# A change to a kernel

A Trainium2 kernel in raw Bass. Each change is traced through the code before it is run; then its result is given, and at the end why.

## The inputs

From the reference program:

~~~python
D_MODEL = 1024
BATCH = 1
SEQ = 512
DEPTH = 1
S5_GROUPS = 16
S5_GROUP_DIM = 16
S5_WIDTH = S5_GROUPS * S5_GROUP_DIM
S5_STATE = 64
S5_DT_MIN = 1e-3
S5_DT_MAX = 1e-1
MLSTM_HEADS = 4
MLSTM_HEAD_DIM = 96
MLSTM_WIDTH = MLSTM_HEADS * MLSTM_HEAD_DIM
MLSTM_CHUNK = 128
CONV_WIDTH = 4
FOX_HEADS = 6
FOX_HEAD_DIM = 64
FOX_WIDTH = FOX_HEADS * FOX_HEAD_DIM
FOX_BLOCK = 128
N_BRANCHES = 3
FFN_HIDDEN = -(-8 * D_MODEL // (3 * 256)) * 256
EPS = 1e-6
IN_SIZES = (S5_WIDTH,
            MLSTM_WIDTH,
            MLSTM_WIDTH,
            MLSTM_WIDTH,
            MLSTM_HEADS,
            MLSTM_HEADS,
            FOX_WIDTH,
            FOX_WIDTH,
            FOX_WIDTH,
            FOX_HEADS,
            N_BRANCHES * D_MODEL)
N_IN = S5_WIDTH + 3 * MLSTM_WIDTH + 2 * MLSTM_HEADS + 3 * FOX_WIDTH + FOX_HEADS + N_BRANCHES * D_MODEL
kernel_name = 'hybrid_s5_mlstm_fox_adaln'
~~~

The reference program's inputs, by name, type and shape:

~~~text
x: float32 [1, 512, 1024]
c: float32 [1, 1024]
mod_w: float32 [1, 1024, 6144]
mod_b: float32 [1, 6144]
norm1_g: float32 [1, 1024]
norm2_g: float32 [1, 1024]
w_in: float32 [1, 1024, 5646]
b_in: float32 [1, 5646]
s5_a_re: float32 [1, 16, 64]
s5_a_im: float32 [1, 16, 64]
s5_log_dt: float32 [1, 16]
s5_b_re: float32 [1, 16, 64, 16]
s5_b_im: float32 [1, 16, 64, 16]
s5_c_re: float32 [1, 16, 16, 64]
s5_c_im: float32 [1, 16, 16, 64]
s5_d: float32 [1, 256]
s5_w_glu: float32 [1, 256, 256]
mlstm_conv_w: float32 [1, 4, 384]
mlstm_conv_b: float32 [1, 384]
mlstm_wq: float32 [1, 4, 96, 96]
mlstm_wk: float32 [1, 4, 96, 96]
mlstm_norm_g: float32 [1, 384]
w_up_s5: float32 [1, 256, 1024]
w_up_mlstm: float32 [1, 384, 1024]
w_up_fox: float32 [1, 384, 1024]
w_out: float32 [1, 1024, 1024]
ffn_w1: float32 [1, 1024, 2816]
ffn_w3: float32 [1, 1024, 2816]
ffn_w2: float32 [1, 2816, 1024]
final_g: float32 [1024]
~~~

## The kernel

This version passes the check below. Parts that the changes do not touch are left out, as marked.

~~~python
import math
from contextlib import ExitStack
import concourse.bass as bass
from concourse import mybir
F32 = mybir.dt.float32
F32R = mybir.dt.float32r
I32 = mybir.dt.int32
ALU = mybir.AluOpType
ACT = mybir.ActivationFunctionType
AX = mybir.AxisListType
P = 128
D = 1024
KB = D // P
L = 512
NT = L // P
# ... lines 16 to 19 left out
NS5 = S5W // GD * NST // P
MH, MD = 4, 96
MW = MH * MD
FH, FD = 6, 64
# ... lines 24 to 38 left out
A_CHUNKS = ([("f", 0)] + [("u", i) for i in range(2)] + [("mqk", i) for i in range(3)]
# ... lines 40 to 42 left out
NA = len(A_CHUNKS)
COL0 = {"u": 0, "mqk": OFF_MQK, "mv": OFF_MQK + MW, "mo": OFF_MQK + 2 * MW,
        "fq": OFF_FQ, "fk": OFF_FQ + FW, "fv": OFF_FQ + 2 * FW, "g": OFF_G}
V_N1, V_N2, V_MOD, V_BIN, V_CW, V_CB, V_NG, V_D = 0, 8, 16, 64, 108, 120, 123, 126
VB = {"u": 0, "mqk": 2, "mv": 5, "mo": 8, "fq": 11, "fk": 14, "fv": 17, "g": 20}
S_UP = NA
S_OUT = S_UP + KB
# ... lines 50 to 54 left out
PJ = [0, 512, 896, 1152]
def bcast(ap, n):
    return ap.unsqueeze(2).broadcast_to([ap.shape[0], ap.shape[1], n])
def build(nc, x, c, mod_w, mod_b, norm1_g, norm2_g, w_in, b_in, a_re, a_im, log_dt, b_re, b_im,
# ... lines 59 to 61 left out
    with es:
        base = (nc.sbuf_base + 127) // 128 * 128
        KiB = 1024
        def at(name, shape, dt, kib):
            return nc.alloc_sbuf_tensor_at(name, shape, dt, offset=base + int(kib * KiB))
        def sem(name):
            return es.enter_context(nc.semaphore(name))
# ... lines 69 to 78 left out
        ones = sm("ones", [P])
        vec = sm("vec", [P])
        s5c = sm("s5c", [P])
        modc = sm("modc", [48])
        gs1 = sm("gs1", [KB])
        gs2 = sm("gs2", [KB])
        cf = sm("cf", [KB])
# ... lines 86 to 131 left out
        X = 131
# ... lines 133 to 146 left out
        Z = X + 29.5
# ... lines 148 to 152 left out
        kf = at("kf", [P, 3, L], F32, Z + 30.125)
        fz = at("fz", [36, L], F32, Z + 30.125)
        rt = at("rt", [36, L], F32, Z + 32.125)
        lf = at("lf", [10, L], F32, Z + 34.125)
        modB = at("modB", [P, 2, KB, 512], F32, Z)
        fcum = at("fcum", [10, L], F32, Z + 36.125)
        rows1 = at("rows1", [P, P], F32, Z + 36.125)
        rows2 = at("rows2", [P, P], F32, Z + 36.625)
        negm = at("negm", [MH, L], F32, Z + 38.125)
        bsrc = at("bsrc", [P, 2, NS5, GD], F32, Z + 38.125)
        bbar = at("bbar", [P, 2, NS5 * GD], F32, Z + 39.125)
        nft = at("nft", [42, 2, L], F32R, Z + 40.125)
        negr = at("negr", [36, L], F32R, Z + 42.125)
        tmpc = at("tmpc", [P, L], F32, Z + 40.125)
# ... lines 167 to 173 stand in the diff
        ym_lo = at("ym_lo", [P, 3, L], F32R, X + 6)
        ys_hi = at("ys_hi", [P, 2, L], F32R, X + 13.5)
# ... lines 176 to 183 stand in the diff
        mt = [at("mt0", [P, 3, L], F32, 115), at("mt1", [P, 3, L], F32, X)]
        sq = at("sq", [P, 2, L], F32, 115)
# ... lines 186 to 193 left out
        aa = at("aa", [P, 2, L], F32, 163)
        sq2 = at("sq2", [P, 2, L], F32, 159)
# ... lines 196 to 203 stand in the diff
        s_const = sem("constants_ready")
        s_zero = sem("zeroed_for_dma")
# ... lines 206 to 215 left out
        w_mm = sem("w_chunk_multiplied")
# ... lines 217 to 221 left out
        s_modp = sem("mod_first_summed_pool")
        s_modd = sem("mod_first_summed_dve")
# ... lines 224 to 236 stand in the diff
        s_xn = sem("x_normalised")
# ... lines 238 to 258 left out
        s_ymm = sem("s5_y_accumulated")
# ... lines 260 to 277 left out
        s_mqkc = sem("mlstm_qk_copied")
        s_ms = sem("mlstm_scores")
        s_md = sem("mlstm_decay_arguments")
        s_me = sem("mlstm_decays")
        s_mp = sem("mlstm_weighted")
# ... lines 283 to 289 left out
        s_hm = sem("mlstm_out")
# ... lines 291 to 297 left out
        s_fo = sem("fox_normalised")
        s_fot = sem("fox_out_transposed")
# ... lines 300 to 306 stand in the diff
        s_up = sem("w_up_gated")
# ... lines 308 to 316 left out
        s_gs2 = sem("scale2_ready")
        s_x1g = sem("x1_scaled")
        s_rb = sem("rstd_broadcast")
        s_h2 = sem("x1_over_rms")
# ... lines 321 to 334 left out
        def win_cols(kind, i):
            c0 = COL0[kind] + P * i
# ... lines 337 to 348 left out
        for s in range(S_F1):
            count[s % 4] += 16 * (3 if s == 0 or S_UP <= s < S_OUT else 1)
# ... lines 351 to 356 left out
        S5_AT = [3 + 2 * i for i in range(NS5)]
        MQK_AT = [18 + 3 * h for h in range(MH)]
        FOX_AT = 31
# ... lines 360 to 368 stand in the diff
        @block.sync
        def _(sp_):
# ... lines 371 to 378 left out
            def first_mod(j, c0=0, n=512):
                sp_.dma_start((modA, modB)[j // 2][:, j % 2, :, c0:c0 + n],
                              mod_w[:, 512 * j + c0:512 * j + c0 + n].rearrange("(k p) n -> p k n", p=P)
                              ).then_inc(s_mod0[j + (c0 > 0)], 16)
# ... lines 383 to 392 left out
            for c0, n, at0 in ((OFF_MF, MH, 0), (OFF_FF, FH, MH), (OFF_MI, MH, 32)):
                sp_.dma_start(raw[:, 0, :, at0:at0 + n],
                              w_in[:, c0:c0 + n].rearrange("(k p) n -> p k n", p=P)).then_inc(w_loaded[0], 16)
# ... lines 396 to 400 left out
            for c0, n, at0 in ((OFF_MF, MH, 0), (OFF_FF, FH, MH), (OFF_MI, MH, 32)):
                sp_.dma_start(fbias[at0:at0 + n, :], b_in[c0:c0 + n].rearrange("(n a) -> n a", a=1)
# ... lines 403 to 406 left out
            for q, src in enumerate((wq, wk)):
                for e, (h, _, p0, p1, d0) in enumerate(HEAD_PARTS):
                    sp_.dma_start(wqk[p0:p1, 6 * q + e, :], src[h, d0:d0 + p1 - p0, :]).then_inc(s_small, 16)
# ... lines 410 to 415 stand in the diff
                if e < KB:
# ... lines 417 to 423 left out
                                  ).then_inc(w_loaded[s % 4], 16)
# ... lines 425 to 444 stand in the diff
                    s = S_F1 + u
                    sp_.wait_ge(w_mm, s - 3 + i * 4)
# ... lines 447 to 450 left out
            with sp_.Fori(0, 2) as i:
                for u in range(12):
                    s = S_F2 + u
                    n, piece = divmod(u, 3)
                    sp_.wait_ge(w_mm, s - 3 + i * 12)
# ... lines 456 to 465 left out
        def _(pool):
            nc.gpsimd.memset(ident[:], 0.0).then_inc(s_const, 1)
            nc.gpsimd.memset(negmask[:], 0.0).then_inc(s_const, 1)
            nc.gpsimd.memset(ones[:], 1.0).then_inc(s_const, 1)
# ... lines 470 to 478 left out
            T, TS = nc.gpsimd.tensor_tensor, nc.gpsimd.tensor_scalar
            pool.wait_ge(s_cf, 1)
            for i, (w, loaded) in enumerate(((modA[:, 0], s_mod0[0]), (modB[:, 1, :, 0:256], s_mod0[3]))):
                pool.wait_ge(loaded, 16)
                T(w, w, bcast(cf[:], w.shape[2]), ALU.mult).then_inc(s_modp, 1)
                for n, half in enumerate((4, 2, 1)):
                    pool.wait_ge(s_modp, 4 * i + n + 1)
                    T(w[:, 0:half], w[:, 0:half], w[:, half:2 * half], ALU.add).then_inc(s_modp, 1)
# ... lines 487 to 517 left out
            for h in range(MH):
                for j in range(NT):
                    pool.wait_ge(s_mp, NT * h + j + 1)
                    dst = pm[:, PJ[j]:PJ[j] + P]
# ... lines 522 to 532 stand in the diff
                    b = n % 2
                    T(mt[b][:, 0], mt[b][:, 0], mt[b][:, 1], ALU.add).then_inc(s_sum, 1)
                    pool.wait_ge(s_sum, 2 * n + 1)
                    T(mt[b][:, 0], mt[b][:, 0], mt[b][:, 2], ALU.add).then_inc(s_sum, 1)
                n = e - 11
                if n >= 1:
                    pool.wait_ge(s_sq, n + 1)
                    if n == 1:
                        T(sqa[:], sq[:, 0], sq[:, 1], ALU.add).then_inc(s_sqa, 1)
                    else:
                        pool.wait_ge(s_sqa, n - 1)
                        T(sqa[:], sqa[:], sq[:, n % 2], ALU.add).then_inc(s_sqa, 1)
# ... lines 545 to 568 stand in the diff
                if n == 1:
                    T(sqa2[:], sq2[:, 0], sq2[:, 1], ALU.add).then_inc(s_sqa, 1)
                else:
                    pool.wait_ge(s_sqa, KB - 3 + n)
                    T(sqa2[:], sqa2[:], sq2[:, n % 2], ALU.add).then_inc(s_sqa, 1)
        @block.scalar
        def _(act):
            steps = [0]
            def link(ins):
                steps[0] += 1
                ins.then_inc(act_step, 1)
                act.wait_ge(act_step, steps[0])
# ... lines 581 to 584 left out
            A(cf[:], s5c[:, 96:104], ACT.Silu).then_inc(s_cf, 1)
# ... lines 586 to 591 left out
            A(rstd[:], ssq[:], ACT.Sqrt, bias=epst[:, 0:1], scale=1.0 / D).then_inc(s_std, 1)
            act.wait_ge(s_scal, 1)
            A(sp[:, SN], sp[:, TH], ACT.Sin).then_inc(s_trig, 1)
            A(sp[:, SH], sp[:, TH], ACT.Sin, scale=0.5).then_inc(s_trig, 1)
            def table(i):
# ... lines 597 to 600 left out
                A(tab_s[:, i], tab_c[:, i], ACT.Sin, scale=TURN).then_inc(s_tab, 1)
                link(A(tab_c[:, i], tab_c[:, i], ACT.Abs))
                A(tab_c[:, i], tab_c[:, i], ACT.Sin, bias=halfpi[:, 0:1], scale=-TURN).then_inc(s_tab, 1)
            def hi(s):
                act.wait_ge(w_loaded[s % 4], SLOT_LOADS[s])
                if s >= 3:
                    act.wait_ge(w_mm, s - 2)
                A(whi[:, s % 3], raw[:, s % 4], ACT.Copy).then_inc(w_hi, 1)
            def evac(s):
                kind, i = A_CHUNKS[s]
                src = ps[s % 2]
                act.wait_ge(w_mm, s + 1)
# ... lines 613 to 618 left out
                if kind in ("u", "mqk", "fk"):
                    dst = {"u": y5, "mqk": mqk, "fk": kf}[kind]
                    A(dst[:, i], src[:], ACT.Identity, bias=b).then_inc(s_evac, 1)
# ... lines 622 to 626 left out
                elif kind == "mo":
                    act.wait_ge(s_halfb, 4)
                    A(mo[:, i], src[:], ACT.Tanh, bias=hb[:, 24 + i:25 + i], scale=0.5).then_inc(s_evac, 1)
                elif kind == "fq":
                    act.wait_ge(s_pad, 4)
                    A(qpad[0:FD, 2 * i, :], src[0:FD, :], ACT.Identity, bias=bq8[0:FD, i:i + 1],
                      scale=FD ** -0.5)
                    A(qpad[FD:P, 2 * i + 1, :], src[FD:P, :], ACT.Identity,
                      bias=bq8[FD:P, i:i + 1], scale=FD ** -0.5).then_inc(s_evac, 1)
# ... lines 636 to 641 stand in the diff
            def v_copy(v):
                act.wait_ge(s_vt, v + 1)
                src = ps[6][:].rearrange("p (t n) -> p t n", n=P)
                if v >= 3:
                    A(vf[:, :, (v - 3) * P:(v - 2) * P], src, ACT.Copy).then_inc(s_vc, 1)
# ... lines 647 to 650 left out
                for c0, c1 in zip(cuts, cuts[1:]):
                    h, d0 = divmod(c0, MD)
                    ins = A(vm[:, :, h, d0:d0 + c1 - c0], src[:, :, c0 - v * P:c1 - v * P], ACT.Copy)
                ins.then_inc(s_vc, 1)
            def fox_copy(n):
                t, h = divmod(n, FH)
# ... lines 657 to 659 left out
                A(pt[:, n % 2, 0:P * (t + 1)], ps[5][:, 0:P * (t + 1)], ACT.Copy).then_inc(s_fc, 1)
            def fox_exp(n):
                t, h = divmod(n, FH)
# ... lines 663 to 668 stand in the diff
            def fox_hi(t):
                act.wait_ge(s_foc, t + 1)
                A(yf_hi[:, :, t * P:(t + 1) * P], fox[:, :, t * P:(t + 1) * P], ACT.Copy).then_inc(s_yhi, 1)
            def row_copy(n):
                act.wait_ge(s_mrow, n + 1)
                w = 512 >> n
                A(modrow[:, n, 0:w], ps[4 + n][0:1, 0:w], ACT.Copy).then_inc(s_mrowc, 1)
            for k in range(KB):
                act.wait_ge(s_xt, k + 1)
                A(xnT[:, k], ps[k % 4][:], ACT.Copy).then_inc(s_xnc, 1)
# ... lines 679 to 683 left out
            act.wait_ge(s_modc, 2)
            for k in range(KB):
                b, g = modc[:, k:k + 1], gs1[:, k:k + 1]
                if k % 2:
                    if k >= 3:
                        act.wait_ge(s_hlo, k - 1)
                    A(hs[:, 1], xnT[:, k], ACT.Identity, bias=b, scale=g).then_inc(s_hs, 1)
                A(h_hi[:, k], xnT[:, k], ACT.Identity, bias=b, scale=g).then_inc(s_hhi, 1)
            hi(2)
            for t in range(1, S_F1):
# ... lines 694 to 705 left out
                if t - 3 in S5_AT:
# ... lines 707 to 713 left out
                    A(bu[:, 1], ps[4][:], ACT.Copy).then_inc(s_buc, 1)
# ... lines 715 to 717 left out
                if t in (10, 12, 14):
# ... lines 719 to 722 left out
                    A(ctmp[:], cx[:, ci], ACT.Tanh, scale=0.5).then_inc(s_convt, 1)
# ... lines 724 to 727 left out
                for h in range(MH):
                    a = MQK_AT[h]
                    if t == a + 3:
# ... lines 731 to 733 left out
                        else:
                            act.wait_ge(s_bu, NS5)
                        A(qr[:, h % 2, :], ps[2][0:MD, :], ACT.Copy, scale=0.5).then_inc(s_mqkc, 1)
                        A(kr[:, h % 2, :], ps[5][0:MD, :], ACT.Copy, scale=0.5 * MD ** -0.5).then_inc(s_mqkc, 1)
                    if t == a + 5:
                        for j in range(NT):
                            w = pm[:, PJ[j]:PJ[j] + L - P * j]
                            act.wait_ge(s_md, NT * h + j + 1)
                            A(w, w, ACT.Exp).then_inc(s_me, 1)
                for i in range(2):
                    if t == 33 + 2 * i:
                        act.wait_ge(s_glu, i + 1)
                        act.wait_ge(s_ymm, NS5)
                        A(pb[:, i], ps[(2, 7)[i]][:], ACT.Tanh, scale=0.5).then_inc(s_glut, 1)
                if t == 36:
                    act.wait_ge(s_mvar, 1)
                    A(mrms[:], mrms[:], ACT.Sqrt, bias=epst[:, 0:1], scale=1.0 / MD).then_inc(s_mstd, 1)
                if t == 38:
                    act.wait_ge(s_y5, 2)
                    act.wait_ge(s_ms, NT * MH)
                    for i in range(2):
                        A(ys_hi[:, i], y5[:, i], ACT.Copy, scale=0.5).then_inc(s_yhi, 1)
                if t == 42:
                    act.wait_ge(s_hm, 3)
                    for i in range(3):
                        A(ym_hi[:, i], hm[:, i], ACT.Identity, scale=ngh[:, i:i + 1]).then_inc(s_yhi, 1)
# ... lines 760 to 768 left out
                if t == NA + 1:
                    fox_hi(0)
                    fox_hi(1)
                if t == NA + 2:
                    fox_hi(2)
                    fox_hi(3)
                n = t - S_UP - 4
                if 0 <= n < KB:
                    act.wait_ge(s_x2t, n + 1)
                    A(xT[:, n], ps[6][:], ACT.Copy).then_inc(s_x2c, 1)
                n = t - S_UP - 3
# ... lines 780 to 795 stand in the diff
                    if n >= 2:
                        act.wait_ge(s_sqa, max(1, n - 2))
                    A(sq[:, n % 2], xT[:, n], ACT.Square).then_inc(s_sq, 1)
            def scaled(n):
                A(x1g[:, n], xT[:, n], ACT.Copy, scale=gs2[:, n:n + 1]).then_inc(s_x1g, 1)
            act.wait_ge(s_gs2, 1)
            act.wait_ge(s_x2t, KB)
            A(warm[:], epst[:], ACT.Sqrt)
            for n in range(S_F1 - 3 - S_OUT):
                scaled(n)
            for n in range(S_F1 - 3 - S_OUT, KB):
# ... lines 807 to 811 left out
            A(rstd[:], ps[6][:, 0:NT], ACT.Sqrt, bias=epst[:, 0:1], scale=1.0 / D).then_inc(s_std, 1)
            act.wait_ge(w_mm, S_F1)
            for s in range(S_F1, S_F1 + 2):
                act.wait_ge(w_loaded[s % 4], SLOT_LOADS[s])
                A(whi4[:, s % 4], raw[:, s % 4], ACT.Copy).then_inc(w_hi, 1)
            for k in range(KB):
                b = modc[:, 24 + k:25 + k]
                act.wait_ge(s_h2, k + 1)
# ... lines 820 to 822 left out
            for s in range(S_F1 + 2, S_F1 + 4):
                act.wait_ge(w_loaded[s % 4], SLOT_LOADS[s])
                A(whi4[:, s % 4], raw[:, s % 4], ACT.Copy).then_inc(w_hi, 1)
            def silu_pair(i, u):
                n = i * 2 + u
                act.wait_ge(w_mm, n * 2 + (S_F1 + 1))
                A(sil[:, u], ps[2 * u][:], ACT.Silu).then_inc(s_sil, 1)
                act.wait_ge(s_act, n + 3)
                A(a_hi[:, bass.ds(n, 1), :].rearrange("p a b -> p (a b)"), aa[:, u], ACT.Copy).then_inc(s_ahi, 1)
            with act.Fori(0, NF // 2 - 1) as i:
                for u in range(2):
                    silu_pair(i, u)
                    for w in range(2):
                        s = S_F1 + 4 + 2 * u + w
                        act.wait_ge(w_loaded[s % 4], SLOT_LOADS[s] + i * 16)
                        act.wait_ge(w_mm, i * 4 + (s - 3))
                        A(whi4[:, s % 4], raw[:, s % 4], ACT.Copy).then_inc(w_hi, 1)
            def hi_w2(q):
# ... lines 841 to 843 left out
                act.wait_ge(w_mm, s - 3)
                A(whi4[:, s % 4, 0:nk], raw[:, s % 4, 0:nk], ACT.Copy).then_inc(w_hi, 1)
# ... lines 846 to 873 left out
        def _(dve):
            V = nc.vector
            steps = [0]
            def link(ins):
                steps[0] += 1
                ins.then_inc(dve_step, 1)
                dve.wait_ge(dve_step, steps[0])
# ... lines 881 to 1117 left out
            def m_weight(h):
                for j in range(NT):
                    dve.wait_ge(s_ms, NT * h + j + 1)
                    dve.wait_ge(s_me, NT * h + j + 1)
                    b, c0 = m_bank[j]
# ... lines 1123 to 1150 left out
            def nft_row(t):
# ... lines 1152 to 1154 left out
                if t == 0:
                    dve.wait_ge(s_ms, NT * MH)
# ... lines 1157 to 1173 left out
            def fox_out(t):
# ... lines 1175 to 1181 left out
                V.tensor_tensor(fo[:].rearrange("p (h n) -> p h n", n=FD),
                                ps[6][:, 0:FW].rearrange("p (h n) -> p h n", n=FD),
                                bcast(rinv[:, FH * t:FH * t + FH], FD), ALU.mult).then_inc(s_fo, 1)
# ... lines 1185 to 1198 left out
            def gated(n):
# ... lines 1200 to 1202 left out
                dve.wait_ge(w_mm, S_UP + n + 1)
                m0, banks = mt[n % 2], ((0, 1, 2), (3, 4, 7))[n % 2]
                for b in range(3):
                    V.scalar_tensor_tensor(out=m0[:, b], in0=gates[:, 8 * b + n], scalar=1.0,
                                           in1=ps[banks[b]][:], op0=ALU.add, op1=ALU.mult).then_inc(s_up, 1)
                if n == KB - 1:
                    for b in (1, 2):
                        dve.wait_ge(*((s_up, 3 * KB) if b == 1 else (s_sum7, 1)))
                        V.tensor_tensor(m0[:, 0], m0[:, 0], m0[:, b], ALU.add).then_inc(s_sum7, 1)
# ... lines 1212 to 1217 stand in the diff
                if t == 39:
                    nft_row(3)
# ... lines 1220 to 1245 left out
                if t in (14, 22):
                    ut = (t - 14) // 8
                    dve.wait_ge(s_ymm, 4 * (ut + 1))
# ... lines 1249 to 1289 left out
                if t == NA + 2:
# ... lines 1291 to 1295 left out
                n = t - S_UP - 3
                if 0 <= n < KB:
                    if n:
                        merge_lo(n - 1)
                    if n < KB - 1:
# ... lines 1301 to 1315 stand in the diff
                        dve.wait_ge(s_modc, 3)
# ... lines 1317 to 1335 stand in the diff
                                       in1=h_hi[:, k].bitcast(F32), op0=ALU.add, op1=ALU.subtract
# ... lines 1337 to 1343 left out
            V.tensor_tensor(dg[:], ident[:].unsqueeze(1).broadcast_to([P, NT, P]), bcast(rstd[:], P),
# ... lines 1345 to 1347 left out
            for k in range(KB):
# ... lines 1349 to 1352 left out
                V.tensor_tensor(htmp[:, k % 4], x1g[:, k], ps[2][:], ALU.mult).then_inc(s_h2, 1)
# ... lines 1354 to 1359 left out
            def act_product(n, u, dst):
                dve.wait_ge(s_sil, n + 1)
                dve.wait_ge(w_mm, n * 2 + (S_F1 + 2))
# ... lines 1363 to 1365 left out
                V.tensor_tensor(dst(a_lo), aa[:, u], dst(a_hi).bitcast(F32), ALU.subtract).then_inc(s_alo, 1)
# ... lines 1367 to 1381 left out
            def column2(n):
                dve.wait_ge(w_mm, S_F2 + 3 * (n + 1))
                residual(n, 4 + n % 2, 40)
            for n in (NF - 2, NF - 1):
                act_product(n, n % 2, lambda a: a[:, n])
# ... lines 1387 to 1394 stand in the diff
                    column2(q // 3 - 2)
# ... lines 1396 to 1404 left out
            for t in range(NT):
                dve.wait_ge(s_fin, NT + t + 1)
                V.scalar_tensor_tensor(out=otok[:, t, 512:D], in0=ps[FBANK[NT + t]][:], scalar=rstd[:, t:t + 1],
                                       in1=gfin[:, 512:D], op0=ALU.mult, op1=ALU.mult).then_inc(s_ot, 1)
        @block.tensor
        def _(pe):
            mm = nc.tensor.matmul
# ... lines 1412 to 1457 left out
            for q in range(2):
                for ut in range(2):
                    c0 = (2 * q + ut) * P
# ... lines 1461 to 1469 left out
            def s5_bu(i):
                if i == 0:
                    pe.wait_ge(s_btc, 4)
                    pe.wait_ge(s_evac, A_CHUNKS.index(("u", 1)) + 1)
# ... lines 1474 to 1476 left out
                mm(ps[4][:], bT[:, 1, i, :], y5[:, i // 4], start=True, stop=True).then_inc(s_bu, 1)
            def s5_y(i):
                pe.wait_ge(s_state, i + 1)
                if i == 0:
                    pe.wait_ge(s_ctc, 8)
                    pe.wait_ge(s_modc, 1)
# ... lines 1483 to 1488 left out
                ins.then_inc(s_ymm, 1)
            def v_transposes(v):
                pe.wait_ge(s_evac, A_CHUNKS.index(("mv", 0)) + v + 1)
# ... lines 1492 to 1499 left out
            def m_qk(h):
                pe.wait_ge(s_cx, 3)
                pe.wait_ge(s_small, 16 * 16)
                if h:
                    pe.wait_ge(s_mqkc, 2 * h)
                if h >= 2:
                    pe.wait_ge(s_mh, h - 1)
                parts = [(e, part[1]) for e, part in enumerate(HEAD_PARTS) if part[0] == h]
                for q, bank in enumerate((2, 5)):
                    for n, (e, tile) in enumerate(parts):
                        ins = mm(ps[bank][0:MD, :], wqk[:, 6 * q + e, :], cx[:, tile], start=(n == 0),
                                 stop=(n == len(parts) - 1))
                ins.then_inc(s_mqk, 1)
            def m_scores(h):
                if h:
                    pe.wait_ge(s_md, NT * h)
                else:
                    pe.wait_ge(s_vc, 6)
                    pe.wait_ge(s_ypre, 2)
                    pe.wait_ge(s_buc, NS5)
                    pe.wait_ge(s_rows_m, 1)
                mm(ps[6][:], sel[0:36, h:h + 1].broadcast_to([36, P]), negr[:], start=True, stop=True)
                pe.wait_ge(s_mqkc, 2 * (h + 1))
                if h:
                    pe.wait_ge(s_mp, NT * h)
                for j in range(NT):
                    b, c0 = {0: (3, 0), 1: (4, 0), 3: (4, 384), 2: (7, 0)}[j]
                    mm(ps[b][:, c0:c0 + L - P * j], kr[:, h % 2, j * P:(j + 1) * P], qr[:, h % 2, j * P:L],
                       start=True, stop=True).then_inc(s_ms, 1)
            def m_numerators(h):
                pe.wait_ge(s_mk, NT * (h + 1))
                pe.wait_ge(s_pad, 3)
                if h < MH - 1:
                    pe.wait_ge(s_mqkc, 2 * (h + 2))
                for t in range(NT):
                    for j in range(t + 1):
                        c0 = PJ[j] + P * (t - j)
                        ins = mm(ps[5][:, t * (MD + 1):(t + 1) * (MD + 1)], pm[:, c0:c0 + P], vm[:, j, h, :],
                                 start=(j == 0), stop=(j == t))
                ins.then_inc(s_mnum, 1)
            def glu(n):
                pe.wait_ge(s_gelu, 2)
                if n == 0:
                    pe.wait_ge(s_mqkc, 2 * MH)
                else:
                    pe.wait_ge(s_mp, NT * MH)
                for k in range(2):
                    ins = mm(ps[(2, 7)[n]][:], wglu[:, k, n * P:(n + 1) * P], y5[:, k], start=(k == 0),
                             stop=(k == 1))
                ins.then_inc(s_glu, 1)
            def m_transposes(i):
                pe.wait_ge(s_mn, 1)
                pe.wait_ge(s_glut, 2)
                if i == 2:
                    pe.wait_ge(s_hm, 1)
# ... lines 1555 to 1557 left out
            def fox_scores(n):
                t, h = divmod(n, FH)
# ... lines 1560 to 1563 left out
                else:
                    pe.wait_ge(s_mp, NT * MH)
                    pe.wait_ge(s_evac, A_CHUNKS.index(("fk", 2)) + 1)
# ... lines 1567 to 1571 left out
            def fox_transposes(n, outs):
                t, h = divmod(n, FH)
# ... lines 1574 to 1576 left out
                else:
                    pe.wait_ge(s_mh, MH)
# ... lines 1579 to 1582 left out
                ins.then_inc(s_ft, 1)
            def fox_pv(n):
                t, h = divmod(n, FH)
                pe.wait_ge(s_fc, n + 1)
                if h == 0:
                    pe.wait_ge(*((s_fo, t) if t else (s_md, NT * MH)))
                for j in range(t + 1):
                    ins = mm(ps[6][:, FD * h:FD * h + FD], pt[:, n % 2, j * P:(j + 1) * P],
                             vf[:, j, FD * h:FD * h + FD], start=(j == 0), stop=(j == t))
                ins.then_inc(s_fv, 1)
            def fox_out_transposes(t, copied):
                pe.wait_ge(s_fo, t + 1)
# ... lines 1595 to 1600 left out
            def mid_jobs(t):
                p = t - FOX_AT
                if 0 <= p - 3 < 12:
# ... lines 1604 to 1610 stand in the diff
                    for i in range(NT):
                        ins = tr(ps[6][:, i * 36:(i + 1) * 36], rt[:, i * P:(i + 1) * P], ident[0:36, 0:36])
                    ins.then_inc(s_rtt, 1)
                if t in S5_AT:
                    s5_bu(S5_AT.index(t))
                if t - 2 in S5_AT:
                    s5_y(S5_AT.index(t - 2))
                if 8 <= t < 14:
                    v_transposes(t - 8)
                for h in range(MH):
                    if t == MQK_AT[h]:
                        m_qk(h)
                    if t == MQK_AT[h] + 2:
                        m_scores(h)
                    if t == MQK_AT[h] + 5:
                        m_numerators(h)
                if t == 30:
                    glu(0)
                if t == 32:
                    glu(1)
                if t == 36:
# ... lines 1632 to 1649 left out
            for s in range(NA):
# ... lines 1651 to 1655 left out
                for k in range(KB):
# ... lines 1657 to 1659 left out
                                   k == 0, k == KB - 1)
                    if k == 3:
# ... lines 1662 to 1676 stand in the diff
                    pe.wait_ge(s_x2, 16)
                else:
# ... lines 1679 to 1682 left out
            for n in range(KB):
                s = S_UP + n
                pe.wait_ge(w_lo, s + 1)
                banks = ((0, 1, 2), (3, 4, 7))[n % 2]
                if n == 0:
                    pe.wait_ge(s_evac, NA)
                    pe.wait_ge(s_hm, 3)
                elif n == 1:
                    pe.wait_ge(s_fe, NT * FH)
                else:
                    pe.wait_ge(s_up, 3 * (n - 1))
                k = 0
                for b, (y_h, y_l, nk, need) in enumerate(((ys_hi, ys_lo, 2, 2), (ym_hi, ym_lo, 3, 5),
                                                          (yf_hi, yf_lo, 3, 9))):
# ... lines 1697 to 1700 left out
                                       i == 0, i == nk - 1)
                        k += 1
# ... lines 1703 to 1709 stand in the diff
                    mm(ps[6][:, c0 + t:c0 + t + 1], acc[:, cols], ones[:, 0:1], start=True, stop=False)
                    ins = mm(ps[6][:, c0 + t:c0 + t + 1], last[:, cols], ones[:, 0:1], start=False, stop=True)
                ins.then_inc(s_sqmm, 1)
            for n in range(KB):
                s = S_OUT + n
                pe.wait_ge(w_lo, s + 1)
                pe.wait_ge(*((s_up, 3 * (KB - 1)) if n < 2 else (s_col, n - 1)))
                for k in range(KB):
# ... lines 1718 to 1731 stand in the diff
            sum_squares(sqa, sq[:, (KB - 1) % 2], 0)
            pe.wait_ge(s_dg, 1)
            mm(ps[2][:], ones[:], dg[:].rearrange("p t n -> p (t n)"), start=True, stop=True).then_inc(s_rb, 1)
            with pe.Fori(0, NF // 2) as i:
                for u in range(2):
                    for w in range(2):
                        s = S_F1 + 2 * u + w
                        pe.wait_ge(w_lo, i * 4 + (s + 1))
                        if w == 0:
                            pe.wait_ge(s_act, i * 2 + (1 + u))
                            if u == 1:
                                pe.wait_ge(s_h2, KB)
                        for k in range(KB):
                            if u == 0 and w == 0:
                                if k in H2_POOL:
                                    pe.wait_ge(s_hlop, H2_POOL.index(k) + 1)
                                else:
                                    pe.wait_ge(s_hlo, KB + k + 1 - sum(j < k for j in H2_POOL))
# ... lines 1750 to 1759 stand in the diff
                    kk = 0
                    for piece in range(3):
# ... lines 1762 to 1769 left out
                        ins.then_inc(w_mm, 1)
            for g in range(2 * NT):
                half, t = divmod(g, NT)
# ... lines 1773 to 1804 left out
~~~

## The check

Each version is built for the chip and then run in the instruction-level simulator with its race detector on. The run must end, and the outputs must be finite and agree with the reference within bounds. A version can fail by a data race, a semaphore race, a deadlock, NaN or inf, wrong values, a read of memory that it has not written, or a refusal by the build. The simulator fills memory that was never written with NaN and refuses most reads of bytes that still belong to an earlier tile.

## Change 1, to the kernel above

~~~diff
--- before.py
+++ after.py
@@ -167,7 +167,6 @@
         cdup = at("cdup", [P, 2, 2, 2, NST], F32, Z + 42.125)
         fo = at("fo", [P, FW], F32, Z + 44.125)
         tmpp = at("tmpp", [P, L], F32, Z + 44.125)
-        macc = at("macc", [P, 2, 256], F32, Z + 44.125)
         modrow = at("modrow", [1, 2, 512], F32, Z + 32.125)
         assert Z + 46.125 <= 207.5
         fox = at("fox", [P, 3, L], F32, X)
@@ -176,8 +175,9 @@
         ys_lo = at("ys_lo", [P, 2, L], F32R, X + 17.5)
         yf_hi = at("yf_hi", [P, 3, L], F32R, Z)
         yf_lo = at("yf_lo", [P, 3, L], F32R, Z + 6)
-        modr = [at(f"modr{i}", [P, KB, 256], F32, kib) for i, kib in
-                enumerate((31, 15, X + 21.5, 67, 83, 99, 75, 91, 107))]
+        slab = at("slab", [P, 4, D], F32, 91)
+        macc = [at("macc0", [P, D], F32, X + 21.5), at("macc1", [P, D], F32, X + 25.5),
+                at("macc2", [P, D], F32, X + 21.5), at("macc3", [P, D], F32, 107)]
         XT = Z + 12.125
         xtok2 = at("xtok2", [P, NT, D], F32, XT)
         xT = at("xT", [P, KB, L], F32, XT + 16)
@@ -196,8 +196,6 @@
         sqa2 = at("sqa2", [P, L], F32, 163)
         gfin = at("gfin", [P, D], F32, 167)
         x1g = at("x1g", [P, KB, L], F32, XT)
-        g2w = at("g2w", [P, KB, 384], F32, XT + 4)
-        g2a = at("g2a", [P, D], F32, XT)
         otok = at("otok", [P, NT, D], F32, 71)
         assert 171 <= XT
         ps = [es.enter_context(nc.psum_tensor(f"bank{i}", [P, 512], F32)) for i in range(8)]
@@ -224,13 +222,9 @@
         s_mrow = sem("mod_row_done")
         s_mrowc = sem("mod_row_copied")
         s_mod1 = sem("mod_first_columns")
-        s_mprod = sem("mod_products")
-        s_mhalf = sem("mod_half_sums")
-        s_mred = sem("mod_reduced")
-        s_modmm = sem("mod_piece_multiplied")
-        s_g2l = sem("gate2_weights_loaded")
-        s_g2 = sem("gate2_steps")
-        s_g2mm = sem("gate2_columns")
+        s_slab = [sem(f"mod_slab_loaded{i}") for i in range(4)]
+        s_slabd = sem("mod_slab_added")
+        s_mcol = sem("mod_group_columns")
         s_modc = sem("mod_columns_ready")
         s_ssq = sem("x_square_sums")
         s_std = sem("std_ready")
@@ -300,7 +294,6 @@
         s_foc = sem("fox_out_copied")
         s_yhi = sem("branch_hi")
         s_ylo = sem("branch_lo")
-        m_loaded = [sem(f"mod_loaded{i}") for i in range(4)]
         s_x2 = sem("x_reloaded")
         s_x2t = sem("x_retransposed")
         s_x2c = sem("x_retransposed_copied")
@@ -360,9 +353,10 @@
         TAB_AT = (2, 3, 4, 5, 7, 8, 9)
         TAB0 = 5
         ANG_STEPS = 7
-        MOD_AT = (4, 5, 6, 7, 8, 9, 10, 11, 11, 12, 13, 13)
-        MOD_SLOT = (0, 1, 2, 3, 4, 5, 2, 6, 7, 8, 3, 4)
-        MOD_COL = (2048, 2304, 2560, 2816, 4096, 4352, 4608, 4864, 3072, 3328, 3584, 3840)
+        LATE = (2, 4, 3, 5)
+        SLAB_T = 24
+        LATE_AT = (26, 29, 32, 34)
+        LATE_BANK = ((7, 480), (7, 488), (6, 400), (6, 408))
         H2_POOL = (2, 5)
         BT_BANK = (2, 3, 6, 1)
         FBANK = (0, 1, 2, 3, 7, 4, 5, 0)
@@ -410,6 +404,13 @@
             for s in range(4, NA):
                 sp_.wait_ge(w_mm, s - 3)
                 sp_.dma_start(raw[:, s % 4], win_cols(*A_CHUNKS[s])).then_inc(w_loaded[s % 4], 16)
+                for q in range(max(0, 3 * (s - SLAB_T)), min(32, 3 * (s - SLAB_T) + 3)):
+                    if q == 0:
+                        sp_.wait_ge(s_ymm, NS5)
+                    if q >= 4:
+                        sp_.wait_ge(s_slabd, q - 3)
+                    k, c0 = q % KB, LATE[q // KB] * D
+                    sp_.dma_start(slab[:, q % 4], mod_w[k * P:(k + 1) * P, c0:c0 + D]).then_inc(s_slab[q % 4], 16)
             for e in range(2 * KB):
                 s = S_UP + e
                 sp_.wait_ge(w_mm, s - 3)
@@ -425,20 +426,6 @@
                 if e == 3:
                     sp_.wait_ge(s_fot, NT)
                     sp_.dma_start(xtok2[:], x.rearrange("(t p) d -> p t d", p=P)).then_inc(s_x2, 16)
-                for d in range(12):
-                    if MOD_AT[d] != e:
-                        continue
-                    if d == 0:
-                        sp_.wait_ge(w_mm, NA)
-                    if d >= 3:
-                        sp_.wait_ge(s_up, 12 if d < 7 else 3 * KB)
-                    if d >= 4:
-                        sp_.wait_ge(s_mprod, d - 3)
-                    if MOD_SLOT[d] in MOD_SLOT[:d]:
-                        sp_.wait_ge(s_mred, MOD_SLOT[:d].index(MOD_SLOT[d]) + 1)
-                    c0 = MOD_COL[d]
-                    sp_.dma_start(modr[MOD_SLOT[d]][:], mod_w[:, c0:c0 + 256].rearrange("(k p) n -> p k n", p=P)
-                                  ).then_inc(m_loaded[d % 4], 16)
             sp_.dma_start(gfin[:], final_g.rearrange("(a n) -> a n", a=1).broadcast_to([P, D])).then_inc(s_gf, 16)
             with sp_.Fori(0, NF // 2) as i:
                 for u in range(4):
@@ -522,11 +509,6 @@
                     nc.gpsimd.affine_select(out=dst, in_=dst, compare_op=ALU.is_ge, fill=0.0, base=0,
                                             pattern=[[1, P]], channel_multiplier=-1).then_inc(s_mk, 1)
             for e in range(2, 18):
-                for d in range(12):
-                    if MOD_AT[d] == e - 1:
-                        pool.wait_ge(s_mprod, d + 1)
-                        w = modr[MOD_SLOT[d]]
-                        T(w[:, 0:4], w[:, 0:4], w[:, 4:8], ALU.add).then_inc(s_mhalf, 1)
                 n = e - 3
                 if 0 <= n < KB - 1:
                     pool.wait_ge(s_up, 3 * (n + 1))
@@ -545,24 +527,6 @@
             for k in H2_POOL:
                 pool.wait_ge(s_hf, k + 1)
                 T(h_lo[:, k], htm2[:, k % 4], h_hi[:, k].bitcast(F32), ALU.subtract).then_inc(s_hlop, 1)
-            step2 = 0
-            for blk, c0 in enumerate(range(0, D, 384)):
-                n = min(384, D - c0)
-                pool.wait_ge(s_h2, KB)
-                pool.dma_start(g2w[:, :, 0:n], mod_w[:, 5 * D + c0:5 * D + c0 + n].rearrange("(k p) n -> p k n", p=P)
-                               ).then_inc(s_g2l, 16)
-                pool.wait_ge(s_g2l, 16 * (blk + 1))
-                T(g2w[:, :, 0:n], g2w[:, :, 0:n], bcast(cf[:], n), ALU.mult).then_inc(s_g2, 1)
-                for half in (4, 2, 1):
-                    step2 += 1
-                    pool.wait_ge(s_g2, step2)
-                    dst = g2w[:, 0:half, 0:n] if half > 1 else g2a[:, c0:c0 + n]
-                    a, b = g2w[:, 0:half, 0:n], g2w[:, half:2 * half, 0:n]
-                    if half == 1:
-                        a, b = g2w[:, 0, 0:n], g2w[:, 1, 0:n]
-                    T(dst, a, b, ALU.add).then_inc(s_g2, 1)
-                step2 += 1
-                pool.wait_ge(s_g2, step2)
             pool.wait_ge(s_alo, NF)
             for n in range(1, KB - 1):
                 pool.wait_ge(s_sq, KB + n + 1)
@@ -636,6 +600,10 @@
                 else:
                     if i == 0:
                         act.wait_ge(s_state, NS5)
+                    if i == 12:
+                        act.wait_ge(s_slabd, 4 * KB)
+                    if i == 20:
+                        act.wait_ge(s_mcol, 4)
                     if i == 22:
                         act.wait_ge(s_y5, 2)
                     A(gates[:, i], src[:], ACT.Tanh, bias=hb[:, i:i + 1], scale=0.5).then_inc(s_evac, 1)
@@ -663,6 +631,8 @@
                 act.wait_ge(s_fm, n + 1)
                 if n >= 2:
                     act.wait_ge(s_ft, n - 1)
+                if n == 0:
+                    act.wait_ge(s_mcol, 3)
                 ln = P * (t + 1)
                 A(pf[:, n % 2, 0:ln], ps[3 + n % 2][:, 0:ln], ACT.Exp, bias=nmx[:, n % 2:n % 2 + 1],
                   accum_out=rsum[:, n:n + 1]).then_inc(s_fe, 1)
@@ -780,16 +750,7 @@
                 if 0 <= n < KB:
                     for m in ([n - 1] if n else []) + ([n] if n == KB - 1 else []):
                         act.wait_ge(*((s_sum7, 2) if m == KB - 1 else (s_sum, 2 * (m + 1))))
-                        if m == 4:
-                            act.wait_ge(s_mred, 2)
                         A(m_hi[:, m], mt[m % 2][:, 0], ACT.Copy, scale=0.5).then_inc(s_mhi, 1)
-                for d in range(12):
-                    if MOD_AT[d] == t - S_UP:
-                        act.wait_ge(m_loaded[d % 4], 16 * (d // 4 + 1))
-                        w = modr[MOD_SLOT[d]]
-                        for k in range(KB):
-                            ins = A(w[:, k], w[:, k], ACT.Copy, scale=cf[:, k:k + 1])
-                        ins.then_inc(s_mprod, 1)
                 n = t - S_OUT - 3
                 if 0 <= n < KB:
                     act.wait_ge(s_col, n + 1)
@@ -1212,6 +1173,29 @@
             def residual(n, bank, g0):
                 V.scalar_tensor_tensor(out=xT[:, n], in0=ps[bank][:], scalar=modc[:, g0 + n:g0 + n + 1],
                                        in1=xT[:, n], op0=ALU.mult, op1=ALU.add).then_inc(s_col, 1)
+            def add_slab(q):
+                g, k = divmod(q, KB)
+                dve.wait_ge(s_slab[q % 4], 16 * (q // 4 + 1))
+                if k == 0:
+                    if g == 2:
+                        dve.wait_ge(s_mcol, 1)
+                    ins = V.tensor_scalar(macc[g][:], slab[:, q % 4], cf[:, 0:1], None, ALU.mult)
+                else:
+                    dve.wait_ge(s_slabd, q)
+                    ins = V.scalar_tensor_tensor(out=macc[g][:], in0=slab[:, q % 4], scalar=cf[:, k:k + 1],
+                                                 in1=macc[g][:], op0=ALU.mult, op1=ALU.add)
+                ins.then_inc(s_slabd, 1)
+            def late_columns(g):
+                dve.wait_ge(s_mcol, g + 1)
+                m0, (bank, c0) = 8 * LATE[g], LATE_BANK[g]
+                ins = V.tensor_tensor(modc[:, m0:m0 + 8], ps[bank][:, c0:c0 + 8],
+                                      vec[:, V_MOD + m0:V_MOD + m0 + 8], ALU.add)
+                if LATE[g] == 4:
+                    link(ins)
+                    V.scalar_tensor_tensor(out=gs2[:], in0=modc[:, 32:40], scalar=1.0, in1=vec[:, V_N2:V_N2 + 8],
+                                           op0=ALU.add, op1=ALU.mult).then_inc(s_gs2, 1)
+                else:
+                    ins.then_inc(s_modc, 1)
             for t in range(1, S_F1):
                 if t == S_UP + 3 + KB - 1:
                     gated(KB - 1)
@@ -1301,15 +1285,11 @@
                         gated(n)
                     else:
                         merge_lo(n)
-                if t == S_OUT + 3:
-                    dve.wait_ge(s_modmm, 4)
-                    V.tensor_tensor(modc[:, 16:24], ps[5][:, 0:8], vec[:, V_MOD + 16:V_MOD + 24],
-                                    ALU.add).then_inc(s_modc, 1)
-                if t == S_UP + MOD_AT[7] + 4:
-                    dve.wait_ge(s_modmm, 8)
-                    link(V.tensor_tensor(modc[:, 32:40], ps[7][:, 0:8], vec[:, V_MOD + 32:V_MOD + 40], ALU.add))
-                    V.scalar_tensor_tensor(out=gs2[:], in0=modc[:, 32:40], scalar=1.0, in1=vec[:, V_N2:V_N2 + 8],
-                                           op0=ALU.add, op1=ALU.mult).then_inc(s_gs2, 1)
+                for q in range(max(0, 3 * (t - SLAB_T)), min(32, 3 * (t - SLAB_T) + 3)):
+                    add_slab(q)
+                for g in range(4):
+                    if t == LATE_AT[g] + 3:
+                        late_columns(g)
                 n = t - S_OUT - 3
                 if 0 <= n < KB:
                     if n == 0:
@@ -1317,19 +1297,9 @@
                         dve.wait_ge(s_x2c, KB)
                     dve.wait_ge(w_mm, S_OUT + n + 1)
                     residual(n, n % 2, 16)
-                for d in range(12):
-                    if MOD_AT[d] == t - S_UP - 2:
-                        dve.wait_ge(s_mhalf, d + 1)
-                        if d >= 2:
-                            dve.wait_ge(s_modmm, d - 1)
-                        V.tensor_reduce(macc[:, d % 2], modr[MOD_SLOT[d]][:, 0:4].rearrange("p k n -> p n k"),
-                                        AX.X, ALU.add).then_inc(s_mred, 1)
             for n in range(S_F1 - 3 - S_OUT, KB):
                 dve.wait_ge(w_mm, S_OUT + n + 1)
                 residual(n, n % 2, 16)
-            dve.wait_ge(s_modmm, 12)
-            V.tensor_tensor(modc[:, 24:32], ps[4][:, 0:8], vec[:, V_MOD + 24:V_MOD + 32],
-                            ALU.add).then_inc(s_modc, 1)
             def h2_lo(k):
                 dve.wait_ge(s_hf, k + 1)
                 V.scalar_tensor_tensor(out=h_lo[:, k], in0=htmp[:, k % 4], scalar=modc[:, 24 + k:25 + k],
@@ -1387,8 +1357,6 @@
                 if n == NF - 2:
                     lo_w2(0)
                     lo_w2(1)
-            dve.wait_ge(s_g2mm, 1)
-            link(V.tensor_tensor(modc[:, 40:48], ps[7][:, 16:24], vec[:, V_MOD + 40:V_MOD + 48], ALU.add))
             for q in range(2, 24):
                 lo_w2(q)
                 if q % 3 == 0 and q >= 6:
@@ -1604,7 +1572,18 @@
                     fox_pv(2 * (p - 3))
                 if 0 <= p - 2 < 12:
                     fox_transposes(2 * (p - 2), max(0, (t - 36) // 3))
+            def late_mod(g):
+                bank, c0 = LATE_BANK[g]
+                pe.wait_ge(s_slabd, KB * (g + 1))
+                if bank == 6:
+                    pe.wait_ge(s_md, NT * MH)
+                for i in range(KB):
+                    ins = mm(ps[bank][:, c0 + i:c0 + i + 1], macc[g][:, i * P:(i + 1) * P], ones[:, 0:1],
+                             start=True, stop=True)
+                ins.then_inc(s_mcol, 1)
             def jobs(t):
+                if t in LATE_AT:
+                    late_mod(LATE_AT.index(t))
                 if t == 5:
                     pe.wait_ge(s_rt, 1)
                     pe.wait_ge(s_ctc, 8)
@@ -1662,15 +1641,6 @@
                         mid_jobs(s)
                 ins.then_inc(w_mm, 1)
                 jobs(s)
-            def late_mod(e):
-                for d in range(12):
-                    if MOD_AT[d] == e:
-                        pe.wait_ge(s_mred, d + 1)
-                        for i in range(2):
-                            col = 2 * d + i
-                            dst = ps[(5, 7, 4)[col // 8]][:, col % 8:col % 8 + 1]
-                            ins = mm(dst, macc[:, d % 2, i * P:(i + 1) * P], ones[:, 0:1], start=True, stop=True)
-                        ins.then_inc(s_modmm, 1)
             def x_again(n):
                 if n == 0:
                     pe.wait_ge(s_foc, NT)
@@ -1703,7 +1673,6 @@
                 ins.then_inc(w_mm, 1)
                 if n:
                     x_again(n - 1)
-                late_mod(n - 1)
             def sum_squares(acc, last, c0):
                 for t in range(NT):
                     cols = slice(t * P, (t + 1) * P)
@@ -1718,14 +1687,11 @@
                     if n == 0 and k == KB - 2:
                         x_again(KB - 1)
                         pe.wait_ge(s_up, 3 * KB)
-                        late_mod(KB - 1)
                     if n == 0:
                         pe.wait_ge(s_mlo, k + 1)
                     ins = split_mm(ps[n % 2][:], whi[:, s % 3, k], wlo[:, s % 4, k], m_hi[:, k], m_lo[:, k],
                                    k == 0, k == KB - 1)
                 ins.then_inc(w_mm, 1)
-                if n:
-                    late_mod(KB + n - 1)
             pe.wait_ge(s_x2c, KB)
             pe.wait_ge(s_sqa, KB - 2)
             pe.wait_ge(s_sq, KB)
@@ -1750,10 +1716,6 @@
                             ins = split_mm(ps[2 * u + w][:], whi4[:, s % 4, k], wlo[:, s % 4, k], h_hi[:, k],
                                            h_lo[:, k], k == 0, k == KB - 1)
                         ins.then_inc(w_mm, 1)
-            pe.wait_ge(s_g2, 12)
-            for m in range(KB):
-                ins = mm(ps[7][:, 16 + m:17 + m], g2a[:, m * P:(m + 1) * P], ones[:, 0:1], start=True, stop=True)
-            ins.then_inc(s_g2mm, 1)
             with pe.Fori(0, 2) as i:
                 for n in range(4):
                     pe.wait_ge(s_col, i * 4 + (KB + n - 1))
~~~

### Trace

1. The diff, in order.
   - `macc` [P,2,256] at Z+44.125 and the `modr` buffers go. `slab` (16 KiB at 91) and `macc0..3` (4 KiB each at X+21.5, X+25.5, X+21.5, 107) arrive.
   - `g2w`, `g2a` and their semaphores go. `s_slab[4]`, `s_slabd` and `s_mcol` arrive.
   - New constants: `LATE` (2,4,3,5), `SLAB_T` 24, `LATE_AT` (26,29,32,34), `LATE_BANK` (7:480, 7:488, 6:400, 6:408).
   - Sync loads 32 slabs, three per step from s=24.
   - Pool loses its half sums and the gate2 work.
   - ACT gains waits in `evac` (gates 0, 12 and 20 region) and in `fox_exp(0)`, and loses the products.
   - DVE gains `add_slab` and `late_columns`.
   - PE gains `late_mod` at the head of `jobs` and loses the old one and the gate2 columns.

2. Sizes. X=131 and Z=160.5. macc0 spans 152.5..156.5 and macc1 156.5..160.5, ending at Z. slab spans 91..107 and macc3 107..111. Everything stays under 207.5.

3. Slab ring. Sync waits `s_slabd >= q-3` before loading q. q=4 needs 1, so slab 0 is consumed. q=31 needs 28, so q=27 is consumed. DVE waits `16*(q//4+1)` on `s_slab[q%4]`; q=31 needs 128, and eight loads on that semaphore give 128. Only one load per semaphore is in flight. This closes.

4. Accumulation. For k=0 the `tensor_scalar` writes all of `macc[g]`. Each later k waits `s_slabd >= q`, so the previous add has completed. Group 2 reuses macc0's bytes and waits `s_mcol >= 1`, which comes after `late_mod(0)` has read them. All operands are F32 in SBUF. This closes.

5. Column counts. Group 0 feeds modc[16:24], group 1 feeds [32:40] with gs2, group 2 feeds [24:32], group 3 feeds [40:48]. `s_modc` goes 2 to 3, 4 and 5. The residual's `s_modc >= 3` follows group 0. Values match the removed computation: cf times mod_w summed over k, then over partitions by `ones`, plus the bias.

6. Is slab overwritten by gates too early? The new waits at i=12 (`s_slabd` 32) and i=20 (`s_mcol` 4) fit gates rows of 2 KiB with row 12 at 91 and row 20 at 107. The allocation of gates is left out, so nothing more can be said.

7. Could those waits form a cycle? With 45 chunks and 24 gates at the end, gate 12 is chunk 33. DVE adds q=30,31 at t=34, and PE waits for 32 in jobs(34), after chunk 34. Whether ACT's evac(33) stands before a `hi` that DVE t=34 needs lies in left-out lines. Gate 20 is chunk 41, well after jobs(34). `fox_exp(0)` needs `s_mcol` 3 from jobs(32). `fox_scores(0)` waits `s_mp` 16, and the last head's exponentials are at ACT t=32, so its scores cannot complete much earlier. No cycle follows from printed lines.

8. Bank 7, t=29. PE runs `late_mod(1)` at the head of jobs(29), waiting only `pe.wait_ge(s_slabd, KB * (g + 1))`, which is 16. On DVE, t=29 gives q=15,16,17, then `late_columns(0)` because LATE_AT[0]+3=29. The value 16 arrives when q=15 ends. DVE still has q=16, q=17 and then the read of `ps[7][:, 480:488]`. PE may meanwhile write `ps[7][:, 488:496]`. Does anything order them? `s_mcol >= 1` orders the read only after the first group's matmuls. `late_mod(1)` has no wait on `s_modc`. Bytes differ, but the bank and all quadrants are the same. The Trainium skill's PSUM page makes a TensorE write together with a VectorE read of one bank and quadrant a collision even at disjoint columns. The pair is open.

9. Same job, next lines: `m_scores(3)` runs in jobs(29), MQK_AT[3]+2. Its j=2 product goes to `ps[7][:, 0:256]`. Its waits are `s_md` 12, `s_mqkc` 8 and `s_mp` 12, all about earlier mLSTM work. None names the read of columns 480..487, so a second writer meets the same read.

10. Bank 7, t=26. `late_mod(0)` precedes `m_scores(2)` in jobs(26). The latter waits `s_mp >= 8`, so DVE has finished reading head 1's bank 7. `late_mod(0)` waits only `s_slabd >= 8`, met by q=7 at DVE t=26. Head 1's exponentials are at ACT t=26. If `m_weight(1)` follows q=7 on DVE, its read of bank 7 is unordered with this write. If it comes earlier in t=26, DVE order closes this pair. The call site is left out.

11. Bank 7, t=32. `glu(1)` in jobs(32) writes all 512 columns of `ps[7]`, including 488..495 which `late_columns(1)` reads at DVE t=32. It waits `s_gelu` 2 and `s_mp` 16. If `m_weight(3)` stands before `late_columns(1)` in t=32, `s_mp` 16 can arrive with the columns unread, a race on the very bytes. If it comes at t=33, DVE's FIFO places the read earlier. Heads are nine chunks short of nothing special: head 1 is at base 21 and head 3 at base 27, and both use the same offset. So an offset of 5 placed early closes step 10 and opens step 11; an offset of 6 does the reverse.

12. Bank 6. `late_mod(2)` waits `s_md` 16, so the decay reads are finished. Group 2's columns 400..407 are read at DVE t=35. `fox_pv(0)` at chunk 34 writes `ps[6][:, 0:64]` and waits only `s_fc` and `s_md` 16. Jobs(34) also writes 408..415, waiting for q=31 at DVE t=34, before the t=35 read. Neither waits for that read. These are same-bank pairs again, at disjoint columns.

13. Do the start flags damage values? Each late column is one start/stop matmul. Each open PV or score group in the bank finishes before another starts, since PE runs in order. Clearing written-bits leaves data in place. No wrong sum arises.

14. Weighing. The ring, counts and arithmetic hold. The certain structural fault is in step 8, repeated in steps 9 and 12: DVE reads the late columns while PE is free to write the same bank, and no semaphore returns from DVE to PE. Steps 10 and 11 add a pair whichever place `m_weight` has, one of them on identical bytes. The possible cycle of step 7 cannot be shown. What remains uncertain is whether disjoint columns of one bank are reported. The forecast is a data race on PSUM bank 7.

Verdict before the run: it fails with a data race (chance of passing: 40 in 100).

### Result

The version failed with a data race.

~~~text
PsumBankConflict: PSUM bank conflict (core 0): PE WRITE(bank7) and the earlier DVE READ(bank7) both use PSUM bank 7, partitions 0-31, and nothing orders them: the earlier instruction is DVE instruction #327 and engine PE is only synchronized with DVE instructions through #322.
Prior Instruction I-2446 : DVE TensorTensor wait:S[mlstm_decays]>=7 out=[dt.float32@pm_105_set+896:[[1280, 128], [1, 256]]] in=[dt.float32@pm_105_set+896:[[1280, 128], [1, 256]], dt.float32@bank7_set:[[512, 128], [1, 256]]] op=AluOpType.mult  update:S[mlstm_weighted]++1
Current Instruction I-4137 :  PE Matmult wait:S[mod_slab_added]>=8 out=[dt.float32@bank7_set+480:[[512, 128], [1, 1]]] in=[dt.float32@ones_51_set:[[128, 128], [1, 1]], dt.float32@macc0_147_set:[[1024, 128], [1, 128]]] start_tensor_calc=True stop_tensor_calc=True tile_size=(128, 128) tile_position=(0, 0) 
~~~

## Trying a fix

Step 10: `mlstm_decays` >= 7 marks head 1's j=2 read, DVE #327; `late_mod(0)` waits only `mod_slab_added` >= 8, covering #322. Both banks need ordering both ways: steps 8, 11 and 12, plus `m_scores(2)` preceding the column read.

~~~diff
--- before.py
+++ after.py
@@ -1141,4 +1141,7 @@
                 else:
                     dve.wait_ge(s_nft, NT)
+                if t == 0:
+                    for g in (2, 3):
+                        late_columns(g)
                 V.tensor_tensor(fo[:].rearrange("p (h n) -> p h n", n=FD),
                                 ps[6][:, 0:FW].rearrange("p (h n) -> p h n", n=FD),
@@ -1188,4 +1191,5 @@
             def late_columns(g):
                 dve.wait_ge(s_mcol, g + 1)
+                dve.wait_ge(*((s_ms, NT * (g + 3)) if g < 2 else (s_fv, FH)))
                 m0, (bank, c0) = 8 * LATE[g], LATE_BANK[g]
                 ins = V.tensor_tensor(modc[:, m0:m0 + 8], ps[bank][:, c0:c0 + 8],
@@ -1288,5 +1292,5 @@
                 for q in range(max(0, 3 * (t - SLAB_T)), min(32, 3 * (t - SLAB_T) + 3)):
                     add_slab(q)
-                for g in range(4):
+                for g in range(2):
                     if t == LATE_AT[g] + 3:
                         late_columns(g)
@@ -1512,4 +1516,5 @@
                 else:
                     pe.wait_ge(s_mp, NT * MH)
+                    pe.wait_ge(s_gs2, 1)
                 for k in range(2):
                     ins = mm(ps[(2, 7)[n]][:], wglu[:, k, n * P:(n + 1) * P], y5[:, k], start=(k == 0),
@@ -1578,4 +1583,8 @@
                 if bank == 6:
                     pe.wait_ge(s_md, NT * MH)
+                else:
+                    pe.wait_ge(s_mp, NT * (g + 2))
+                    if g == 1:
+                        pe.wait_ge(s_modc, 3)
                 for i in range(KB):
                     ins = mm(ps[bank][:, c0 + i:c0 + i + 1], macc[g][:, i * P:(i + 1) * P], ones[:, 0:1],
~~~

In bank 7, `s_mp`, `s_modc`, `s_ms` and `s_gs2` place each PE write on one side of each column read. Groups 2 and 3 move into `fox_out(0)`, between `s_fv` 6 and `s_fo` 1, when `fox_pv(6)` is held. The matmuls for them precede it in PE order, and `s_modc` still counts 3, 4, 5. Remaining risks are the left-out call sites, the ACT wait of step 7, and an aliasing fault hidden behind the first race. Chance of passing: 70 in 100.

The patched version passed the check.

The run confirms that the five hunks together give an order that the check accepts. It does not show that each wait is needed, and the patched version was not run on a chip. The patch cures the fault and keeps the slab scheme. The columns of groups 2 and 3 are no longer read at t=35 and t=37; their reads now stand in `fox_out(0)`, before the instruction that raises `s_fo`. The cause's "Both banks need ordering both ways: steps 8, 11 and 12" likely goes too far for step 11: `s_mp` 16 likely already covers that read, so `s_gs2` in `glu(1)` likely adds nothing. The wait on `s_modc` in `late_mod(1)` is likely spare too, since `s_mp` 12 beside it likely already follows `late_columns(0)` on DVE.

## Why change 1 failed

The rule that decides is bank × quadrant, not address. It is on the Trainium skill's PSUM page, which measures such a pair as a collision with wrong reads even at disjoint columns, so a chip could be harmed too where the two accesses overlap in time.

Before the change, `m_scores(2)` was the next printed writer of bank 7 after that read, and its `pe.wait_ge(s_mp, NT * h)` held it back. The change put matmuls ahead of that wait.

The trace in hindsight. Step 10 left the reported pair conditional because the `m_weight` call site is left out; the message settles that the read follows q=7. Step 14 blamed another pair as the main one: "The certain structural fault is in step 8". The reported read is `m_weight(1)`, not the late columns.

Step 9, "a second writer meets the same read", is likely false in that direction: `s_mp` 12 needs `m_weight(2)`, which by the message's order likely follows `late_columns(0)` on DVE. Step 14's "repeated in steps 9 and 12" falls with it as far as step 9 goes. The other direction was missed: no printed wait puts that read after the j=2 product of `m_scores(2)`. Step 11's identical-byte race likely closes through `s_mp` 16.

The doubt on disjoint columns is settled: 0 to 255 against 480 is reported. Steps 8 and 12 name further unordered pairs, which no run reported; the patched version orders them. Step 7's possible cycle did not appear in the patched version. Step 6 rested on left-out lines. Step 1 counts gate 0 among the new waits in `evac`, but its wait stands unchanged in the diff; only those at 12 and 20 are new.

To carry over. When a matmul is slotted into spare columns of a PSUM bank that another engine reads, check that the writer is ordered after every earlier read of the same bank and quadrant, that the new read is ordered after every write issued there before it, and that the next writer is ordered after the new read. A wait that already implies the order is enough.
